# A change to a kernel

A Trainium2 kernel in raw Bass. Each change is traced through the code before it is run; then its result is given, and at the end why.

## The inputs

From the reference program:

~~~python
D_MODEL = 1024
BATCH = 1
SEQ = 512
DEPTH = 2
DEC_BATCH = 8
DEC_SEQ = 1
PAST_LEN = 2048
PAGE_SIZE = 128
MIX_HALF = D_MODEL // 2
SC_WIDTH = MIX_HALF
SC_K = 3
GLA_HEADS = 4
GLA_DV = MIX_HALF // GLA_HEADS
GLA_DK = GLA_DV // 2
GLA_RANK = 16
GLA_TAU = 16.0
GLA_CHUNK = 16
FOX_HEADS = 8
FOX_HD = MIX_HALF // FOX_HEADS
Q_BLOCK = 128
FOX_BIAS_LO = 3.0
FOX_BIAS_HI = 12.0
CF_WIDTH = MIX_HALF
CF_K = 31
D_FF = ((8 * D_MODEL + 3 * 256 - 1) // (3 * 256)) * 256
DN_ALPHA = (2 * DEPTH) ** 0.25
DN_BETA = (8 * DEPTH) ** -0.25
EPS = 1e-5
AB_SPLITS = (SC_WIDTH, SC_WIDTH, SC_WIDTH, GLA_HEADS * GLA_DK, GLA_HEADS * GLA_DK, GLA_HEADS * GLA_DV, GLA_HEADS * GLA_DV, GLA_RANK)
CD_SPLITS = (FOX_HEADS * FOX_HD, FOX_HEADS * FOX_HD, FOX_HEADS * FOX_HD, FOX_HEADS, CF_WIDTH, CF_WIDTH)
F32 = jnp.float32
kernel_name = 'hybrid_conv_gla_fox_conformer_step'
~~~

The reference program's inputs, by name, type and shape:

~~~text
x_prompt: float32 [1, 512, 1024]
x_sample: float32 [8, 1, 1024]
state_conv_a: float32 [8, 2, 512]
state_gla: float32 [8, 4, 64, 128]
cache_k: float32 [160, 128, 8, 64]
cache_v: float32 [160, 128, 8, 64]
cache_logf: float32 [160, 128, 8]
state_conv_d: float32 [8, 30, 512]
page_table: int32 [8, 16]
ab_w_in: float32 [1024, 3088]
ab_conv_w: float32 [3, 512]
gla_w_gate2: float32 [16, 256]
gla_b_gate: float32 [256]
gla_norm_g: float32 [128]
ab_w_out: float32 [1024, 1024]
cd_w_in: float32 [1024, 2568]
fox_b_f: float32 [8]
cf_conv_w: float32 [31, 512]
cf_conv_b: float32 [512]
cf_ln_g: float32 [512]
cf_ln_b: float32 [512]
cd_w_out: float32 [1024, 1024]
ffn_w_in: float32 [2, 1024, 5632]
ffn_w_out: float32 [2, 2816, 1024]
ln_g: float32 [2, 2, 1024]
ln_b: float32 [2, 2, 1024]
~~~

## The kernel

This version passes the check below. Parts that the changes do not touch are left out, as marked.

~~~python
from contextlib import ExitStack
import numpy as np
import concourse.bass as bass
from concourse import mybir
F32 = mybir.dt.float32
F32R = mybir.dt.float32r
BF16 = mybir.dt.bfloat16
I32 = mybir.dt.int32
ALU = mybir.AluOpType
ACT = mybir.ActivationFunctionType
AX = mybir.AxisListType.X
P = 128
D = 1024
KD = D // P
TP = 512
TS = 8
T = TP + TS
HT = T // 2
NB = 8
# ... lines 20 to 27 left out
CENTERED = (3, 4, 0, 5, 1, 6, 2, 7)
NEG = -1e30
GC = TP // P
# ... lines 31 to 35 left out
TILES_AB = 24
TILES_CD = 20
AB_V, AB_Q, AB_K, AB_CG, AB_HV, AB_BG, AB_G = 0, 4, 6, 8, 12, 16, 20
CD_Q, CD_K, CD_V, CD_GATE, CD_A = 0, 4, 8, 12, 16
_PARAMS = [("ln_g", 32), ("ln_b", 32), ("conv_a", 12), ("conv_d", 124), ("cf_b", 4), ("cf_g", 4), ("cf_lb", 4),
           ("b_gate", 2), ("norm_g", 1), ("b_f", 1), ("w_gate2", 256), ("w_r", 128), ("w_f", 320)]
# ... lines 42 to 46 left out
CONST_AT = {"ident": 0, "ones": 128, "later": 256, "scan": 384, "pick": 896, "causal": 904}
CONST_COLS = 904 + 128
IMASK_COLS = LEVELS * 64 + 128
def bass_hybrid_step(nc, A, O):
    with ExitStack() as ctx:
# ... lines 52 to 54 left out
        def sem(name):
            return ctx.enter_context(nc.semaphore(name))
        TB = T * 4
        x = at("x", [P, KD, T], 0)
        o_xs = KD * TB
        xh = at("xh", [P, KD, T], o_xs, F32R)
        xl = at("xl", [P, KD, T], o_xs + KD * TB, F32R)
# ... lines 62 to 78 left out
        table = keep("table", [1, NB * PAGES], I32)
# ... lines 80 to 83 left out
        conv_a_state = keep("conv_a_state", [P, 4, TS, 2])
        tap_t = at("tap_t", [P, 4 - DVE_TILES, TP], small[0])
        o_lf_pages = small[0]
        lf_pages = keep("lf_pages", [P, PAGES, NB, 8])
        qblk = keep("qblk", [P, 4, NB, 2])
# ... lines 89 to 91 left out
        small_c = keep("small_c", [P, 64])
        small_d = keep("small_d", [P, 64])
        tiny = keep("tiny", [P, 16])
# ... lines 95 to 97 left out
        def par_of(name, w):
            return par[:, PARAM_AT[name]:PARAM_AT[name] + w]
        ident = con[:, 0:128]
# ... lines 101 to 110 left out
        pj = at("pj", [P, TILES_AB, T], o_z)
        o_g = o_z + TILES_AB * TB
        attn = at("attn", [P, GC * 4, P], o_g)
        vtok = at("vtok", [P, GC, 512], o_g + 8192)
        gla_o = at("gla_o", [P, 4, T], o_g + 24576)
        gla_s0 = at("gla_s0", [P, NB, 2, P], o_g + 24576 + 8320)
        assert 24576 + 8320 + 8192 + TILES_AB * TB <= zone
        kwtok = at("kwtok", [P, GC, 256], o_xs)
        gla_s = at("gla_s", [P, GC, 2, P], o_xs + 4096)
        gla_kv = at("gla_kv", [P, NB, 2, P], o_z + AB_V * TB)
# ... lines 121 to 128 left out
        vsam = at("vsam", [NB, 512], o_rstd)
# ... lines 130 to 140 left out
        s_all = at("s_all", [P, NB, 8, PAGES + 1], o_k + 32768)
        decay = at("decay", [P, NB, 8, PAGES], o_k + 32768 + 4352)
        ext_d = at("ext_d", [P, 4, TS, 31], o_k + 32768 + 8448)
        prod_d = at("prod_d", [P, 4, TS, 31], o_xs + 8192)
        vtok2 = at("vtok2", [P, GC, 512], o_xs)
# ... lines 146 to 150 left out
        v_st = [at(f"v_st{i}", [P, GC, P], o) for i, o in enumerate((o_xs + 18432, o_gate_t + TB))]
# ... lines 152 to 159 left out
        ps = ctx.enter_context(nc.psum_tensor("ps", [P, 8, 512], F32))
# ... lines 161 to 168 left out
        x_hi = sem("x_hi")
        x_split = sem("x_split")
        acc_free = [sem(f"acc_free{i}") for i in range(2)]
# ... lines 172 to 190 left out
        hid_hi = sem("hid_hi")
        hid_split = sem("hid_split")
        out_sent = sem("out_sent")
        y_sent = sem("y_sent")
        logf_sent = sem("logf_sent")
        r_sum, r_copied, z_sum, z_pre, z_log, log_a = (sem(n) for n in ("r_sum", "r_copied", "z_sum", "z_pre", "z_log", "log_a"))
        v_turned, v_tok = sem("v_turned"), sem("v_tok")
        lv_diff, lv_exp, lv_qk, lv_scores, lv_kept = (sem(n) for n in ("lv_diff", "lv_exp", "lv_qk", "lv_scores", "lv_kept"))
# ... lines 199 to 206 stand in the diff
        f_sum, f_pre, f_log, f_done, later_in, later_sum, decay_ready, rows_used, q_staged, ks_copied, kt_done, p_staged, v_masked = (
            sem(n) for n in ("f_sum", "f_pre", "f_log", "f_done", "later_in", "later_sum", "decay_ready", "rows_used", "q_staged", "ks_copied",
                          "kt_done", "p_staged", "v_masked"))
        fox_staged, s_ready, neg_max, exp_done, p_ready, p_turned, pt_copied, pv_done, o_evac = (
            sem(n) for n in ("fox_staged", "s_ready", "neg_max", "exp_done", "p_ready", "p_turned", "pt_copied", "pv_done", "o_evac"))
        self_in, self_sum = sem("self_in"), sem("self_sum")
        page_in = [sem(f"page_in{i}") for i in range(4)]
        lf_in = sem("lf_in")
# ... lines 215 to 230 left out
        def _(sp):
# ... lines 232 to 246 left out
            sp.dma_start(conv_a_state[:], A["conv_a_state"]).then_inc(state_in, 16)
            sp.dma_start(gla_s0[:], A["gla_state"]).then_inc(state_in, 16)
# ... lines 249 to 253 left out
            with sp.Fori(0, NB) as i:
# ... lines 255 to 262 left out
            with sp.Fori(NB, 11) as i:
# ... lines 264 to 293 left out
            with sp.Fori(1, NB) as b:
# ... lines 295 to 305 left out
        def _(act):
            own = [0]
            def link(ins):
                own[0] += 1
                ins.then_inc(act_own, 1)
                act.wait_ge(act_own, own[0])
            act.wait_ge(par_in, 32)
            nc.scalar.activation(ident_b[:], ident, ACT.Copy)
            nc.scalar.activation(causal_b[:], con[:, 904:1032], ACT.Copy).then_inc(setup, 1)
            act.wait_ge(setup, 2)
            act.sem_inc(exp_done, 2)
            act.sem_inc(pt_copied, 2)
            act.sem_inc(ks_copied, 2)
# ... lines 319 to 322 left out
            def next_rounded(name, i, j, last):
                s = PH[name][0]
                b = BLOCKS.get(name, KD)
                if last and j >= 4 - SPLIT:
# ... lines 327 to 359 left out
            def split_rows(src, k):
                nc.scalar.activation(xh[:, k, :], src, ACT.Copy).then_inc(x_hi, 1)
            def normalise_d():
                g, b = par_of("cf_g", 4), par_of("cf_lb", 4)
# ... lines 364 to 388 left out
            def normalise_x(idx, split):
# ... lines 390 to 393 left out
                for k in range(KD + 1):
# ... lines 395 to 398 left out
                    if k > 0 and split:
                        act.wait_ge(ln_out, base + k)
                        split_rows(x[:, k - 1, :], k - 1)
            def gate_up(name):
                s, _, _, _ = PH[name]
                m0 = 0 if name == "f0_in" else 22
                def tile(i, j):
                    m = i * 2 + j // 2
                    act.wait_ge(slot_used, i * 4 + (SPLIT + s + j + 1))
                    if j % 2 == 0:
# ... lines 409 to 411 left out
                        nc.scalar.sem_inc(acc_free[0], 1)
# ... lines 413 to 419 left out
            for k in range(KD):
                act.wait_ge(x_in, 32)
                split_rows(x[:, k, :], k)
# ... lines 423 to 426 left out
            def linear_attention(i):
                if i == 0:
                    act.wait_ge(z_sum, 1)
                    for t in range(2):
                        last = nc.scalar.activation(halves(zpre[:, t, :]), ps[:, 4 + 2 * t:6 + 2 * t, 0:HT], ACT.Identity,
                                                    bias=par[:, PARAM_AT["b_gate"] + t:PARAM_AT["b_gate"] + t + 1])
                    link(last)
# ... lines 434 to 436 left out
                elif i == 1:
                    act.wait_ge(v_turned, 1)
                    for c in range(GC):
                        last = nc.scalar.activation(vtok[:, c, :], ps[:, 4 + c, :], ACT.Copy)
                    last.then_inc(v_tok, 1)
                    act.wait_ge(log_a, 1)
                    nc.scalar.activation(tiny[:].rearrange("p (a b) -> p a b", a=2), loga[:, :, TP:T], ACT.Exp).then_inc(sam_decay, 1)
                    level_exps(range(4))
                elif i == 2:
                    act.wait_ge(vsam_turned, 1)
                    nc.scalar.activation(vsam[:], ps[0:NB, 7, :], ACT.Copy).then_inc(vsam_copied, 1)
# ... lines 448 to 454 left out
                else:
                    for j in range(2):
                        act.wait_ge(acc_free[j], TILES_AB // 2 + 1)
                    nc.scalar.activation(pj[:, AB_G:AB_G + 4, :], pj[:, AB_G:AB_G + 4, :], ACT.Silu).then_inc(g_silu, 1)
            product("ab_in", behind=linear_attention)
            act.wait_ge(kw_turned, 1)
            for c in range(GC):
                last = nc.scalar.activation(kwtok[:, c, :], ps[:, 4 + c // 2, 256 * (c % 2):256 * (c % 2) + 256], ACT.Copy)
            last.then_inc(kw_tok, 1)
            for c in range(GC):
                act.wait_ge(o_sum, c + 1)
                nc.scalar.activation(gla_o[:, :, P * c:P * c + P].rearrange("p (a c) t -> p c a t", c=2),
                                     ps[:, 2 * (c % 2):2 * (c % 2) + 2, 0:256].rearrange("p c (a t) -> p c a t", a=2),
                                     ACT.Copy).then_inc(o_copied, 1)
            act.wait_ge(sam_o, 1)
            link(nc.scalar.activation(gla_o[:, :, TP:T].rearrange("p (a c) b -> p c a b", c=2),
                                      ps[:, 0:2, 0:2 * TS].rearrange("p c (a b) -> p c a b", a=2), ACT.Copy))
            act.wait_ge(o_copied, GC)
            nc.scalar.activation(rms_sq[:], gla_o[:], ACT.Square).then_inc(rms_squared, 1)
            act.wait_ge(rms_eps, 1)
# ... lines 475 to 484 stand in the diff
            product_and_squares("f0_out", 1)
            normalise_x(1, True)
            def forget_gates():
                act.wait_ge(f_sum, 1)
                link(nc.scalar.activation(halves(frow[0][:]), ps[0:40, 4:6, 0:HT], ACT.Identity,
                                          bias=par[0:40, PARAM_AT["b_f"]:PARAM_AT["b_f"] + 1]))
                link(nc.scalar.activation(frow[1][:], frow[0][:], ACT.Abs))
# ... lines 492 to 502 left out
            for c in range(GC):
                last = nc.scalar.activation(vtok2[:, c, :], ps[:, c, :], ACT.Copy)
            last.then_inc(v_tok, 1)
            act.wait_ge(acc_free[1], PH["cd_in"][2] // 2 + 10 + 1)
            act.wait_ge(acc_free[0], PH["cd_in"][2] // 2 + 10 + 1)
# ... lines 508 to 510 left out
            def exps(i, u):
# ... lines 512 to 515 left out
                nc.scalar.activation(prob[:, u % 2, 0:P * (tt + 1)], ps[:, u % 2, 0:P * (tt + 1)], ACT.Exp,
                                     bias=tiny[:, u % 2:u % 2 + 1], accum_out=tiny[:, 2 + u % 2:3 + u % 2]).then_inc(exp_done, 1)
# ... lines 518 to 524 left out
            def stage(hp, at_):
                i, one = hp
                pair = i * 2 + one
                if at_ == 1:
                    nc.scalar.activation(q_st[one][:], pj2[:, bass.ds(pair, 1), 0:TP].rearrange("p o n -> p (o n)"),
                                         ACT.Copy, scale=64 ** -0.5)
                elif at_ == 0:
                    nc.scalar.activation(k_st[one][:, 0:TP], pj2[:, bass.ds(pair + CD_K, 1), 0:TP].rearrange("p o n -> p (o n)"),
                                         ACT.Copy)
                elif at_ in (2, 3):
                    h2 = at_ - 2
                    nc.scalar.activation(hsel[one][:, h2, :], hrow[:], ACT.Copy, scale=pick[:, bass.ds(pair * 2 + h2, 1)])
# ... lines 537 to 541 left out
            with act.Fori(0, 2) as i:
                act.wait_ge(pv_done, i * 16 + 2)
                for part in range(5):
                    stage((i, 0), part)
# ... lines 546 to 560 left out
            for k in range(KD):
                split_rows(pj2[:, k if k < 4 else CD_GATE + k - 4, :], k)
# ... lines 563 to 569 left out
        def _(pool):
            def rest(n, j, b):
                pool.wait_ge(w_rounded, n + 1)
                nc.gpsimd.tensor_tensor(wl[:, j % SPLIT, 0:b * P], raw[:, j, 0:b * P],
                                        wh[:, j % SPLIT, 0:b * P].bitcast(F32), ALU.subtract).then_inc(w_rest, 1)
            def next_rest(name, i, j, last):
                s = PH[name][0]
                b = BLOCKS.get(name, KD)
                if last and j >= 4 - SPLIT:
# ... lines 579 to 599 left out
            def hidden(name):
                m0 = 0 if name == "f0_in" else 22
                def tile(i, j):
                    if j % 2 == 1:
                        m = i * 2 + j // 2
                        pool.wait_ge(hid_hi, m0 + m + 1)
                        nc.gpsimd.tensor_tensor(hl[:, bass.ds(m, 1), :].rearrange("p o n -> p (o n)"), hid_t[:],
                                                hh[:, bass.ds(m, 1), :].rearrange("p o n -> p (o n)").bitcast(F32),
                                                ALU.subtract).then_inc(hid_split, 1)
                return tile
            def x_rest(lo):
                for k in range(KD):
                    pool.wait_ge(x_hi, lo + k + 1)
                    nc.gpsimd.tensor_tensor(xl[:, k, :], x[:, k, :], xh[:, k, :].bitcast(F32), ALU.subtract).then_inc(x_split, 1)
            nc.gpsimd.memset(zeros[:], 0.0)
            nc.gpsimd.memset(eps_c[:], EPS).then_inc(setup, 1)
            pool.sem_inc(hid_split, 1)
# ... lines 617 to 623 left out
            pool.wait_ge(conv_a_ready, 1)
            pool.dma_start(O["conv_a_p"], pj[:, AB_CG:AB_CG + 4, TP - 2:TP]).then_inc(out_sent, 16)
            pool.dma_start(O["conv_a_s"], conv_a_state[:]).then_inc(out_sent, 16)
            pool.wait_ge(state_c, GC)
            pool.dma_start(O["gla_p"], gla_s[:, GC - 1]).then_inc(out_sent, 16)
            pool.wait_ge(sam_state, 1)
            pool.dma_start(O["gla_s"], gla_s0[:]).then_inc(out_sent, 16)
# ... lines 631 to 636 left out
            pool.wait_ge(acc_free[1], PH["cd_in"][2] // 2 + 10 + 1)
            pool.wait_ge(acc_free[0], PH["cd_in"][2] // 2 + 10 + 1)
# ... lines 639 to 643 left out
            wd = par_of("conv_d", 4 * CF_TAPS).rearrange("p (t j) -> p t j", j=CF_TAPS)
# ... lines 645 to 648 left out
            with pool.Fori(1, CF_TAPS) as j:
                pool.wait_ge(pool_tap, j * POOL_TILES)
                for t in range(DVE_TILES, 4):
                    nc.gpsimd.tensor_tensor(tap_t[:, t - DVE_TILES, :], upad[:, t, bass.ds(j, TP)],
                                            wd[:, t, bass.ds(j, 1)].to_broadcast([P, TP]), ALU.mult).then_inc(tap_product, 1)
                pool.wait_ge(tap_product, j * POOL_TILES)
                for t in range(DVE_TILES, 4):
                    nc.gpsimd.tensor_tensor(pj2[:, CD_GATE + t, 0:TP], pj2[:, CD_GATE + t, 0:TP], tap_t[:, t - DVE_TILES, :],
                                            ALU.add).then_inc(pool_tap, 1)
# ... lines 658 to 665 left out
        def _(pe):
            pe.sem_inc(slot_used, SPLIT)
            pe.sem_inc(p_turned, 2)
            pe.sem_inc(pv_done, 2)
            pe.sem_inc(pages_free, 4)
            pe.sem_inc(pv_all, 1)
# ... lines 672 to 677 left out
            def product(name, split=None, idx=None, behind_first=None, behind_tile=None, behind_body=None):
                s, slots, t, _ = PH[name]
                def body(i, first_slots=False, behind=None):
                    for j in range(4):
                        n = s + i * 4 + j
                        pe.wait_ge(w_rest, n + 1)
                        if name in BLOCKS:
                            par2, tile, first, lastk = j // 2, t // 2 + i, j % 2 == 0, j % 2 == 1
                            if first:
                                pe.wait_ge(acc_free[par2], tile + 1)
# ... lines 688 to 693 left out
                        else:
                            pe.wait_ge(acc_free[j % 2], t // 2 + i * 2 + j // 2 + 1)
                            out = [ps[:, 2 * (j % 2) + h, 0:HT] for h in range(2)]
                            for k in range(KD):
                                if first_slots and j == 0:
                                    pe.wait_ge(x_split, split + k + 1)
                                mm = three(out, j % 2, k, k, xh, xl, k == 0, k == KD - 1)
# ... lines 701 to 767 left out
            def level_scores(l):
# ... lines 769 to 772 left out
                for u in range(GC * 4):
                    h2, hp, c = u % 2, u // 2 % 2, u // 4
                    r0, place = 64 * h2, 2 * c + hp
                    rows = qk[l % 2][r0:r0 + 64, hp, P * c:P * c + P]
                    bank = 4 + 2 * (l % 2) + h2
# ... lines 778 to 781 left out
            def diagonal_scores(part):
                pe.wait_ge(lv_kept, LEVELS - 1 + part)
                for u in range(8):
                    h2, hp, c = u % 2, u // 2 % 2, 2 * part + u // 4
                    r0, place = 64 * h2, 2 * (c % 2) + hp
                    bank = (4 + 2 * ((LEVELS + part) % 2)) + h2
                    mm = nc.tensor.matmul(ps[:, bank, P * place:P * place + P],
                                          pj[r0:r0 + 64, AB_K + hp, P * c:P * c + P],
                                          pj[r0:r0 + 64, AB_Q + hp, P * c:P * c + P], start=True, stop=True)
                mm.then_inc(lv_scores, 1)
            def linear_attention(i):
# ... lines 793 to 800 left out
                elif i == 1:
                    pe.wait_ge(z_log, 1)
                    for j in range(2):
                        pe.wait_ge(acc_free[j], 2 + 1)
                    for c in range(GC):
                        for h in range(4):
                            mm = nc.tensor.transpose(ps[:, 4 + c, P * h:P * h + P], pj[:, AB_V + h, P * c:P * c + P], ident)
                    mm.then_inc(v_turned, 1)
                elif i == 2:
                    pe.wait_ge(v_tok, 1)
                    for h in range(4):
                        mm = nc.tensor.transpose(ps[0:NB, 7, P * h:P * h + P], pj[:, AB_V + h, TP:T], ident)
                    mm.then_inc(vsam_turned, 1)
                    level_scores(0)
                    pe.wait_ge(vsam_copied, 1)
                    level_scores(1)
                elif i <= 4:
                    level_scores(2 * i - 4)
                    level_scores(2 * i - 3)
                else:
                    level_scores(6)
# ... lines 822 to 827 stand in the diff
                for hp in range(2):
# ... lines 829 to 834 stand in the diff
                for hp in range(2):
# ... lines 836 to 841 stand in the diff
                if c >= 2:
                    pe.wait_ge(o_copied, c - 1)
                for h in range(4):
                    r0, hp = 64 * (h % 2), h // 2
                    out = ps[:, 2 * (c % 2) + h % 2, P * hp:P * hp + P]
                    mm = nc.tensor.matmul(out, vtok[:, c, P * h:P * h + P], attn[:, 8 * (h % 2) + 2 * c + hp, :], start=True, stop=c == 0)
                    if c > 0:
# ... lines 849 to 862 stand in the diff
                for h in range(4):
                    r0, hp = 64 * (h % 2), h // 2
                    mm = nc.tensor.matmul(ps[:, h % 2, TS * hp + b:TS * hp + b + 1], gla_s0[r0:r0 + 64, b, hp, :],
                                          pj[r0:r0 + 64, AB_Q + hp, TP + b:TP + b + 1], start=True, stop=True)
            mm.then_inc(sam_o, 1)
            pe.wait_ge(rms_squared, 1)
            for h in range(4):
                for c in range(GC):
                    nc.tensor.matmul(ps[:, 5, GC * h + c:GC * h + c + 1], rms_sq[:, h, P * c:P * c + P], ones[:, 0:1],
                                     start=True, stop=True)
                mm = nc.tensor.matmul(ps[0:TS, 5, 16 + h:17 + h], rms_sq[:, h, TP:T], ones[:, 0:1], start=True, stop=True)
            mm.then_inc(rms_sum, 1)
            pe.wait_ge(rms_root, 1)
# ... lines 876 to 884 stand in the diff
            sums(0)
            product("f0_in", split=2 * KD)
            product("f0_out", idx=1)
            sums(1)
            def forget_logits():
                for h in range(2):
                    for k in range(KD):
                        a = PARAM_AT["w_f"] + 40 * k
# ... lines 893 to 895 left out
            def turn_scores(b):
                pe.wait_ge(ks_copied, b + 3)
                pe.wait_ge(s_ready_all, b)
                for s in range(4):
                    mm = nc.tensor.transpose(ps[:, 6, P * s:P * s + P], score_rows[:, P * s:P * s + P], ident)
                mm.then_inc(kt_done, 1)
            def key_slots(i, j, first):
# ... lines 903 to 921 left out
                if first and j == 1:
                    pe.wait_ge(later_in, 1)
                    for h in range(2):
# ... lines 925 to 929 left out
                        mm = nc.tensor.matmul(out.rearrange("p (g n) -> p g n", g=8), ones[0:8, :],
                                              small_b[0:8, None, :].to_broadcast([8, 8, 64]), start=False, stop=True)
                    mm.then_inc(later_sum, 1)
            product("cd_in", split=3 * KD, behind_first=forget_logits, behind_tile=key_slots)
            turn_scores(NB - 1)
            pe.wait_ge(acc_free[0], PH["cd_in"][2] // 2 + 10 + 1)
            pe.wait_ge(acc_free[1], PH["cd_in"][2] // 2 + 10 + 1)
            for c in range(GC):
                for h in range(4):
                    mm = nc.tensor.transpose(ps[:, c, P * h:P * h + P], pj2[:, CD_V + h, P * c:P * c + P], ident)
# ... lines 940 to 943 left out
            nc.tensor.transpose(ps[0:64, 5, 0:P], small_a[:], ident).then_inc(m_turned, 1)
# ... lines 945 to 947 left out
            nc.tensor.matmul(ps[:, 7, 0:64], ones, small_c[:], start=True, stop=True).then_inc(l_sum, 1)
            nc.tensor.matmul(ps[:, 6, 64:128], ones[0:1, :], s_all[0:1, :, :, PAGES].rearrange("p b h -> p (b h)"),
                             start=True, stop=True).then_inc(self_cast, 1)
            def scores(i, u):
                one, h2, tt = u // 8, u // 4 % 2, u % 4
                r0, w = 64 * h2, P * (tt + 1)
# ... lines 954 to 958 left out
                nc.tensor.matmul(out, grow[:, P * tt:P * tt + P], hsel[one][:, h2, 0:w], start=False, stop=False)
                nc.tensor.matmul(ps[:, u % 2, P * tt:w], ident_b[:], causal_b[:], start=False, stop=True).then_inc(s_ready, 1)
            def turned(i, u):
# ... lines 962 to 964 left out
                for c in range(u % 4 + 1):
                    mm = nc.tensor.transpose(ps[:, 2 + u % 2, P * c:P * c + P], prob[:, u % 2, P * c:P * c + P], ident)
                mm.then_inc(p_turned, 1)
            def outputs(i, u):
                one, h2, tt = u // 8, u // 4 % 2, u % 4
                r0 = 64 * h2
# ... lines 971 to 1013 left out
        def _(dve):
            own = [0]
            V = nc.vector
            def link(ins):
                own[0] += 1
                ins.then_inc(dve_own, 1)
                dve.wait_ge(dve_own, own[0])
            for free in (acc_free[0], acc_free[1], hid_ready, o_evac):
                dve.sem_inc(free, 1)
            def acc(j):
                return ps[:, 2 * (j % 2):2 * (j % 2) + 2, 0:HT]
            def copy_tile(name, dst, m, j):
                dve.wait_ge(slot_used, m + (SPLIT + PH[name][0] + 1))
                V.tensor_copy(dst[:, bass.ds(m, 1), :].rearrange("p o (h n) -> p (o h) n", h=2), acc(j))\
                    .then_inc(acc_free[j % 2], 1)
# ... lines 1029 to 1032 left out
            def residual_and_center(name, idx):
                s, slots, t, tiles = PH[name]
                j, base = LN_OF[idx], LN_BASE[idx]
                def add_squares(i):
# ... lines 1037 to 1039 left out
                    V.tensor_tensor(gate_t[:], gate_t[:], hid_t[:], ALU.add).then_inc(ln_added, 1)
                done = 0
                for m in range(tiles):
                    dve.wait_ge(slot_used, SPLIT + s + (m + 1) * slots // tiles)
                    V.scalar_tensor_tensor(out=halves(x[:, m, :]), in0=halves(x[:, m, :]), scalar=ALPHA, in1=acc(m),
                                           op0=ALU.mult, op1=ALU.add).then_inc(acc_free[m % 2], 1)
                    if m > 0:
                        dve.wait_ge(acc_free[m % 2], (t + m) // 2 + 2)
                    if m == 1:
                        dve.wait_ge(acc_free[0], t // 2 + 2)
                        link(V.tensor_tensor(rstd[:], x[:, 0, :], x[:, 1, :], ALU.add))
                    elif m == 2:
                        V.tensor_tensor(rstd[:], rstd[:], x[:, 2, :], ALU.add).then_inc(ln_first, 1)
                    elif m == 4:
                        dve.wait_ge(acc_free[1], (t + 3) // 2 + 2)
                        dve.wait_ge(ln_guess, j + 1)
                    if m >= 4:
                        first = done
                        while done < (3, 5, 7, 8)[m - 4]:
                            k = CENTERED[done]
                            V.scalar_tensor_tensor(out=halves(x[:, k, :]), in0=ps[:, 4:6, 0:HT], scalar=-1.0 / (P * GUESS),
                                                   in1=halves(x[:, k, :]), op0=ALU.mult, op1=ALU.add).then_inc(ln_centered, 1)
                            done += 1
                        if m < 7:
                            dve.wait_ge(ln_centered, base + done)
                            if m == 4:
                                link(V.tensor_tensor(rstd[:], x[:, CENTERED[0], :], x[:, CENTERED[1], :], ALU.add))
                                first = 2
                            for i in range(first, done):
                                last = V.tensor_tensor(rstd[:], rstd[:], x[:, CENTERED[i], :], ALU.add)
                                if i == 6:
                                    last.then_inc(ln_part, 1)
                                else:
                                    link(last)
                            for i in range(max(first, 1) if m > 4 else 1, done):
                                add_squares(i)
            def normalise_x(idx):
# ... lines 1077 to 1080 left out
                def center(k):
                    return V.scalar_tensor_tensor(out=halves(x[:, k, :]), in0=ps[:, 6:8, 0:HT], scalar=-1.0 / D,
                                                  in1=halves(x[:, k, :]), op0=ALU.mult, op1=ALU.add)
                center(0)
                dve.wait_ge(ln_var, idx + 1)
                V.scalar_tensor_tensor(out=halves(rstd[:]), in0=ps[:, 4:6, 0:HT], scalar=1.0 / D, in1=halves(rstd[:]),
                                       op0=ALU.mult, op1=ALU.subtract).then_inc(ln_veps, 1)
                for k in range(1, KD):
                    last = center(k)
                dve.wait_ge(ln_std, idx + 1)
                link(last)
# ... lines 1092 to 1094 left out
            def rest_rows(src, lo):
                for k in range(KD):
                    dve.wait_ge(x_hi, lo + k + 1)
                    V.tensor_tensor(xl[:, k, :], src(k), xh[:, k, :].bitcast(F32), ALU.subtract).then_inc(x_split, 1)
            def normalise_d():
# ... lines 1100 to 1103 left out
                for k in range(n):
                    V.scalar_tensor_tensor(out=halves(src(k)), in0=ps[:, 4:6, 0:HT], scalar=-1.0 / (P * n),
                                           in1=halves(src(k)), op0=ALU.mult, op1=ALU.add).then_inc(ln_centered, 1)
# ... lines 1107 to 1115 left out
            def hidden(name):
                s, _, _, _ = PH[name]
                m0 = 0 if name == "f0_in" else 22
                with dve.Fori(0, 22) as m:
# ... lines 1120 to 1124 left out
                    dve.sem_inc(acc_free[1], 1)
# ... lines 1126 to 1128 left out
            rest_rows(x_rows, 0)
            dve.wait_ge(r_sum, 1)
            V.tensor_copy(halves(r_t[:]), ps[0:16, 4:6, 0:HT]).then_inc(r_copied, 1)
            copy_tiles("ab_in", pj, 0, 4)
            dve.wait_ge(par_in, 32)
            dve.wait_ge(z_log, 1)
            link(V.scalar_tensor_tensor(out=loga[:], in0=zpre[:], scalar=0.0, in1=zexp[:], op0=ALU.min, op1=ALU.subtract))
            V.tensor_scalar(loga[:], loga[:], 1.0 / 16.0, None, ALU.mult).then_inc(log_a, 1)
            dve.wait_ge(log_a, 1)
            for t in range(2):
                last = V.tensor_tensor_scan(gcum[:, t, :], scan_on, loga[:, t, 0:TP], 0.0, ALU.mult, ALU.add)
            link(last)
            copy_tiles("ab_in", pj, 4, 8)
            dve.wait_ge(acc_free[0], 4 + 1)
            dve.wait_ge(acc_free[1], 4 + 1)
            link(V.tensor_scalar(pj[:, AB_Q:AB_Q + 2, :], pj[:, AB_Q:AB_Q + 2, :], 64 ** -0.5, None, ALU.mult))
            dve.wait_ge(state_in, 64)
            def level_diff(l):
# ... lines 1147 to 1149 left out
                mid = g[:, :, half - 1:half].to_broadcast([P, 2 * TP // (2 * half), half])
                V.tensor_tensor(d[:, :, half:], g[:, :, half:], mid, ALU.subtract)
                V.tensor_tensor(d[:, :, 0:half], mid, g[:, :, 0:half], ALU.subtract).then_inc(lv_diff, 1)
            def level_qk(l):
# ... lines 1154 to 1157 left out
                q, k = by_block(pj[:, AB_Q:AB_Q + 2, 0:TP]), by_block(pj[:, AB_K:AB_K + 2, 0:TP])
# ... lines 1159 to 1163 left out
            def level_keep(l):
# ... lines 1165 to 1169 left out
                mask = imask[:, None, 64 * l:64 * l + 64].to_broadcast([P, 16, 64]).rearrange("p u (n b) -> p u n b", b=half)
# ... lines 1171 to 1184 left out
            U, Y = AB_CG, AB_HV
            wa = par_of("conv_a", 12).rearrange("p (t j) -> p t j", j=3)
            def conv_a(part):
                if part == 0:
                    link(V.tensor_tensor(pj[:, U:U + 4, :], pj[:, U:U + 4, :], pj[:, Y:Y + 4, :], ALU.mult))
                elif part == 1:
                    for t in range(4):
                        last = V.tensor_scalar(pj[:, Y + t, :], pj[:, U + t, :], wa[:, t, 2:3], None, ALU.mult)
                    link(last)
                else:
                    s = part - 1
                    for t in range(4):
                        V.scalar_tensor_tensor(out=pj[:, Y + t, s:TP], in0=pj[:, U + t, 0:TP - s], scalar=wa[:, t, 2 - s:3 - s],
                                               in1=pj[:, Y + t, s:TP], op0=ALU.mult, op1=ALU.add)
                        last = V.scalar_tensor_tensor(out=pj[:, Y + t, TP:T], in0=conv_a_state[:, t, :, 2 - s],
                                                      scalar=wa[:, t, 2 - s:3 - s], in1=pj[:, Y + t, TP:T],
                                                      op0=ALU.mult, op1=ALU.add)
                    link(last)
            for i in range(2, 6):
                for j in range(4):
                    copy_tile("ab_in", pj, 4 * i + j, j)
                    if i == 5:
                        conv_a(j)
                l = 2 * i - 4
                level_keep(l)
# ... lines 1210 to 1215 stand in the diff
                if i == 2:
                    next_diff(l + 5)
                if i == 4:
                    dve.wait_ge(lv_qk, LEVELS)
                    V.tensor_tensor(gdiff[:, 0].rearrange("p t (n b) -> p (t n) b", b=P),
                                    g4[:, :, P - 1:P].to_broadcast([P, 8, P]), g4, ALU.subtract).then_inc(kw_diff, 1)
            dve.wait_ge(kw_exp, 1)
            V.tensor_tensor(qk[0][:], pj[:, AB_K:AB_K + 2, 0:TP], gdiff[:, 0], ALU.mult)
            V.tensor_tensor(qk[1][:], pj[:, AB_Q:AB_Q + 2, 0:TP], gdiff[:, 1], ALU.mult).then_inc(kw_ready, 1)
            for part in range(2):
                bank = 4 + 2 * ((LEVELS + part) % 2)
                dve.wait_ge(lv_scores, LEVELS + part + 1)
                dve.wait_ge(lv_kept, LEVELS + part)
# ... lines 1229 to 1238 stand in the diff
                    dve.wait_ge(state_c, c)
                for hp in range(2):
                    for h2 in range(2):
                        r = slice(64 * h2, 64 * h2 + 64)
                        src = ps[r, 4 + c, 256 * hp + P * h2:256 * hp + P * h2 + P]
                        if c == 0:
                            last = V.tensor_copy(gla_s[r, 0, hp, :], src)
                        else:
                            last = V.scalar_tensor_tensor(out=gla_s[r, c, hp, :], in0=gla_s[r, c - 1, hp, :],
# ... lines 1248 to 1279 stand in the diff
            residual_and_center("f0_out", 1)
            normalise_x(1)
            dve.wait_ge(lf_in, 16 * PAGES * NB)
            lfp = lf_pages[:].rearrange("p g b h -> p g (b h)")
            V.memset(lf_later[:, PAGES - 1, :], 0.0)
            link(V.tensor_copy(lf_later[:, PAGES - 2, :], lfp[:, PAGES - 1, :]))
            for g in range(PAGES - 3, -1, -1):
                link(V.tensor_tensor(lf_later[:, g, :], lf_later[:, g + 1, :], lfp[:, g + 1, :], ALU.add))
            copy_tiles("cd_in", pj2, 0, 4)
            for j in range(2):
                dve.wait_ge(acc_free[j], PH["cd_in"][2] // 2 + 2 + 1)
            for h2 in range(2):
                r = slice(64 * h2, 64 * h2 + 64)
                last = V.tensor_scalar(qblk[r, :, :, h2], pj2[r, CD_Q:CD_Q + 4, TP:T], 64 ** -0.5, None, ALU.mult)
            link(last)
# ... lines 1295 to 1302 left out
            link(V.tensor_scalar(t4, e, 1.0, None, ALU.add))
            link(V.scalar_tensor_tensor(out=t5, in0=t4, scalar=-1.0, in1=e, op0=ALU.add, op1=ALU.subtract))
            link(V.reciprocal(t4, t4))
            link(V.tensor_tensor(t5, t5, t4, ALU.mult))
            link(V.tensor_tensor(t5, t5, lf, ALU.subtract))
            link(V.scalar_tensor_tensor(out=lf, in0=z, scalar=0.0, in1=t5, op0=ALU.min, op1=ALU.add))
            dve.sem_inc(f_done, 1)
            link(V.tensor_tensor(small_b[0:8, :].rearrange("p (b h) -> p b h", h=8),
                                 lf[0:8, TP:T][:, :, None].to_broadcast([8, NB, 8]),
                                 ident[0:8, None, 0:8].to_broadcast([8, NB, 8]), ALU.mult))
            dve.sem_inc(later_in, 1)
            link(V.memset(t4[:, 0:TP], 1.0))
            V.tensor_tensor_scan(t5[:, 0:TP], t4[:, 0:TP], lf[:, 0:TP], 0.0, ALU.mult, ALU.add).then_inc(f_done, 1)
            def add_decay(b):
                dve.wait_ge(kt_done, b + 1)
                one = bass.ds(b, 1)
                V.tensor_tensor(s_all[:, one, :, 0:PAGES].rearrange("p o h (s g) -> p (o h) s g", s=4),
                                ps[:, 6, :].rearrange("p (s g c) -> p c s g", s=4, g=4)[:, 0:8],
                                decay[:, one].rearrange("p o h (s g) -> p (o h) s g", s=4), ALU.add).then_inc(s_ready_all, 1)
            def tiles_and_keys(i, first=False, last=False):
                for j in range(4):
# ... lines 1324 to 1331 left out
                    if (j == 1 and not first) or (j == 3 and not last):
# ... lines 1333 to 1336 left out
            tiles_and_keys(4, last=True)
            add_decay(NB - 1)
            a0 = PH["cd_in"][2] // 2 + 10 + 1
            dve.wait_ge(acc_free[0], a0)
            dve.wait_ge(acc_free[1], a0)
            V.tensor_tensor(small_a[:].rearrange("p (a b c) -> p a b c", a=4, b=NB), qblk[:],
                            pj2[:, CD_K:CD_K + 4, TP:T][:, :, :, None].to_broadcast([P, 4, NB, 2]), ALU.mult).then_inc(self_in, 1)
# ... lines 1344 to 1351 left out
            V.tensor_copy(s_all[0:1, :, :, PAGES].rearrange("p b (a c) -> p b a c", a=4),
                          ps[0:1, 5, 0:64].rearrange("p (a b c) -> p b a c", a=4, b=NB)).then_inc(s_ready_all, 1)
            dve.wait_ge(s_ready_all, NB + 1)
# ... lines 1355 to 1358 left out
            link(V.tensor_reduce(small_c[0:64, 0:1], ps[0:64, 5, 0:P], AX, ALU.max))
            V.tensor_scalar(small_b[0:64, :], ident[0:64, 0:64], small_c[0:64, 0:1], None, ALU.mult).then_inc(m_diag, 1)
            dve.wait_ge(m_cast, 1)
            V.tensor_tensor(sa, sa, ps[:, 6, 0:64][:, :, None].to_broadcast([P, 64, PAGES + 1]), ALU.subtract).then_inc(s_shifted, 1)
            dve.wait_ge(d_sig, 1)
            U = CD_GATE
            wd = par_of("conv_d", 4 * CF_TAPS).rearrange("p (t j) -> p t j", j=CF_TAPS)
            link(V.tensor_tensor(pj2[:, U:U + 4, :], pj2[:, U:U + 4, :], pj2[:, CD_A:CD_A + 4, :], ALU.mult))
            V.memset(upad[:, :, 0:U_PAD], 0.0)
            link(V.tensor_copy(upad[:, :, U_PAD:U_PAD + TP], pj2[:, U:U + 4, 0:TP]))
            dve.sem_inc(u_ready, 1)
            for t in range(DVE_TILES):
                V.tensor_scalar(pj2[:, U + t, 0:TP], upad[:, t, 0:TP], wd[:, t, 0:1], None, ALU.mult).then_inc(d_tap, 1)
            dve.wait_ge(p_all, 1)
            V.tensor_reduce(small_c[:], sa, AX, ALU.add).then_inc(l_part, 1)
# ... lines 1374 to 1376 left out
            def unit_max(i, u):
                tt = u % 4
                dve.wait_ge(s_ready, i * 16 + (u + 1))
                V.tensor_reduce(tiny[:, u % 2:u % 2 + 1], ps[:, u % 2, 0:P * (tt + 1)], AX, ALU.max, negate=True).then_inc(neg_max, 1)
# ... lines 1381 to 1389 left out
            with dve.Fori(0, 2) as i:
# ... lines 1391 to 1393 left out
                for u in range(16):
                    tt = u % 4
                    dve.wait_ge(exp_done, i * 16 + (u + 3))
                    V.reciprocal(tiny[:, 4 + u % 2:5 + u % 2], tiny[:, 2 + u % 2:3 + u % 2]).then_inc(dve_own, 1)
                    dve.wait_ge(dve_own, i * 16 + (o0 + u + 1))
                    V.tensor_scalar(prob[:, u % 2, 0:P * (tt + 1)], prob[:, u % 2, 0:P * (tt + 1)],
                                    tiny[:, 4 + u % 2:5 + u % 2], None, ALU.mult).then_inc(p_ready, 1)
                    if u < 15:
                        unit_max(i, u + 1)
                    if u > 0:
                        j = i * TAPS + u
                        dve.wait_ge(d_tap, DVE_TILES * u + i * (DVE_TILES * TAPS))
                        for t in range(DVE_TILES):
                            V.scalar_tensor_tensor(out=pj2[:, U + t, 0:TP], in0=upad[:, t, bass.ds(j, TP)],
                                                   scalar=wd[:, t, bass.ds(j, 1)], in1=pj2[:, U + t, 0:TP],
                                                   op0=ALU.mult, op1=ALU.add).then_inc(d_tap, 1)
                    if tt == 3:
# ... lines 1411 to 1413 left out
                        V.tensor_tensor(v_rows[:].rearrange("p (h d) -> p h d", h=8),
                                        ps[:, 5 + 2 * (b % 2), :].rearrange("p (h d) -> p h d", h=8),
                                        pick[:, :, None].to_broadcast([P, 8, 64]), ALU.mult).then_inc(v_masked, 1)
# ... lines 1417 to 1423 left out
            link(V.tensor_copy(ext_d[:, :, :, CF_TAPS - 1], pj2[:, U:U + 4, TP:T]))
            link(V.tensor_tensor(prod_d[:], ext_d[:], wd[:, :, None, :].to_broadcast([P, 4, TS, CF_TAPS]), ALU.mult))
            V.tensor_reduce(pj2[:, U:U + 4, TP:T], prod_d[:], AX, ALU.add).then_inc(d_u, 1)
            dve.wait_ge(self_cast, 1)
            dve.wait_ge(pv_all, NB + 1)
            for h2 in range(2):
                r = slice(64 * h2, 64 * h2 + 64)
                def of(ap):
                    return ap.rearrange("p (b a c) -> p a b c", b=NB, a=4)[:, :, :, h2]
# ... lines 1433 to 1435 left out
                link(V.tensor_tensor(acc_o, acc_o, past, ALU.add))
                last = V.tensor_tensor(pj2[r, CD_Q:CD_Q + 4, TP:T], acc_o, of(small_d[r, :]), ALU.mult)
            last.then_inc(y_cd, 1)
            normalise_d()
            rest_rows(lambda k: pj2[:, k if k < 4 else CD_GATE + k - 4, :], 4 * KD)
# ... lines 1441 to 1452 left out
_OUTS = {
    "y": (P, KD, T), "conv_a_p": (P, 4, 2), "conv_a_s": (P, 4, TS, 2), "gla_p": (P, 2, P), "gla_s": (P, NB, 2, P),
# ... lines 1455 to 1561 left out
~~~

## The check

Each version is built for the chip and then run in the instruction-level simulator with its race detector on. The run must end, and the outputs must be finite and agree with the reference within bounds. A version can fail by a data race, a semaphore race, a deadlock, NaN or inf, wrong values, a read of memory that it has not written, or a refusal by the build. The simulator fills memory that was never written with NaN and refuses most reads of bytes that still belong to an earlier tile.

## Change 1, to the kernel above

~~~diff
--- before.py
+++ after.py
@@ -199,8 +199,8 @@
         attn_zero = sem("attn_zero")
         kw_diff, kw_exp, kw_ready, kw_turned, kw_tok = (sem(n) for n in ("kw_diff", "kw_exp", "kw_ready", "kw_turned", "kw_tok"))
         kv_sum, state_c, o_sum, o_copied = (sem(n) for n in ("kv_sum", "state_c", "o_sum", "o_copied"))
-        sam_decay, vsam_turned, vsam_copied, vb_sum, vb_used, sam_state, sam_o = (
-            sem(n) for n in ("sam_decay", "vsam_turned", "vsam_copied", "vb_sum", "vb_used", "sam_state", "sam_o"))
+        sam_decay, sam_decayed, vsam_turned, vsam_copied, vb_sum, vb_used, sam_state, sam_o = (
+            sem(n) for n in ("sam_decay", "sam_decayed", "vsam_turned", "vsam_copied", "vb_sum", "vb_used", "sam_state", "sam_o"))
         rms_squared, rms_sum, rms_eps, rms_std, rms_root, rms_cast, g_silu, conv_y, y_ab = (
             sem(n) for n in ("rms_squared", "rms_sum", "rms_eps", "rms_std", "rms_root", "rms_cast", "g_silu", "conv_y", "y_ab"))
         conv_a_ready = sem("conv_a_ready")
@@ -475,10 +475,11 @@
             nc.scalar.activation(small_c[:, 0:20], small_c[:, 0:20], ACT.Sqrt).then_inc(rms_std, 1)
             act.wait_ge(out_sent, 16 * OUT_AB)
             act.wait_ge(conv_y, 1)
-            for k in range(KD):
-                if k == 4:
-                    act.wait_ge(y_ab, 1)
-                split_rows(pj[:, AB_HV + k, :] if k < 4 else gla_o[:, k - 4, :], k)
+            for k in range(4):
+                split_rows(pj[:, AB_HV + k, :], k)
+            for h in range(4):
+                act.wait_ge(y_ab, h + 1)
+                split_rows(gla_o[:, h, :], 4 + h)
             product_and_squares("ab_out", 0)
             normalise_x(0, True)
             product("f0_in", gate_up("f0_in"))
@@ -822,6 +823,14 @@
                     for part in range(2):
                         diagonal_scores(part)
             product("ab_in", split=0, behind_body=linear_attention)
+            def sample_values(part):
+                for b in range(4 * part, 4 * part + 4):
+                    mm = nc.tensor.matmul(ps[:, b % 4, :], ident[0:NB, b:b + 1].to_broadcast([NB, P]), vsam[:],
+                                          start=True, stop=True)
+                mm.then_inc(vb_sum, 1)
+            for j in range(2):
+                pe.wait_ge(acc_free[j], TILES_AB // 2 + 1)
+            sample_values(0)
             pe.wait_ge(kw_ready, 1)
             pe.wait_ge(lv_kept, LEVELS + 2)
             for c in range(GC):
@@ -829,6 +838,8 @@
                     mm = nc.tensor.transpose(ps[:, 4 + c // 2, 256 * (c % 2) + P * hp:256 * (c % 2) + P * hp + P],
                                              qk[0][:, hp, P * c:P * c + P], ident)
             mm.then_inc(kw_turned, 1)
+            pe.wait_ge(vb_used, 1)
+            sample_values(1)
             pe.wait_ge(kw_tok, 1)
             pe.wait_ge(v_tok, 1)
             for c in range(GC):
@@ -836,6 +847,7 @@
                     mm = nc.tensor.matmul(ps[:, 4 + c, 256 * hp:256 * hp + 256], kwtok[:, c, P * hp:P * hp + P],
                                           vtok[:, c, 256 * hp:256 * hp + 256], start=True, stop=True)
                 mm.then_inc(kv_sum, 1)
+            pe.wait_ge(vb_used, 2)
             for c in range(GC):
                 if c > 0:
                     pe.wait_ge(state_c, c)
@@ -849,14 +861,6 @@
                         mm = nc.tensor.matmul(out, gla_s[r0:r0 + 64, c - 1, hp, :],
                                               qk[1][r0:r0 + 64, hp, P * c:P * c + P], start=False, stop=True)
                 mm.then_inc(o_sum, 1)
-            pe.wait_ge(state_c, GC)
-            for b in range(NB):
-                if b == 4:
-                    pe.wait_ge(vb_used, 1)
-                mm = nc.tensor.matmul(ps[:, 4 + b % 4, :], ident[0:NB, b:b + 1].to_broadcast([NB, P]), vsam[:],
-                                      start=True, stop=True)
-                if b % 4 == 3:
-                    mm.then_inc(vb_sum, 1)
             pe.wait_ge(sam_state, 1)
             pe.wait_ge(o_copied, GC - 1)
             for b in range(NB):
@@ -876,9 +880,9 @@
             for h in range(4):
                 for c in range(GC):
                     at_ = GC * h + c
-                    nc.tensor.matmul(ps[:, h, P * c:P * c + P], small_c[:, at_:at_ + 1].to_broadcast([P, P]), ident,
+                    nc.tensor.matmul(ps[:, 4 + h, P * c:P * c + P], small_c[:, at_:at_ + 1].to_broadcast([P, P]), ident,
                                      start=True, stop=True)
-                mm = nc.tensor.matmul(ps[:, 4, TS * h:TS * h + TS], small_c[0:TS, 16 + h:17 + h].to_broadcast([TS, P]),
+                mm = nc.tensor.matmul(ps[:, 3, TS * h:TS * h + TS], small_c[0:TS, 16 + h:17 + h].to_broadcast([TS, P]),
                                       ident[0:TS, 0:TS], start=True, stop=True)
             mm.then_inc(rms_cast, 1)
             product("ab_out", split=KD, idx=0)
@@ -1210,6 +1214,11 @@
                 if i < 5:
                     level_qk(l + 2)
                     level_keep(l + 1)
+                if i == 3:
+                    dve.wait_ge(sam_decay, 1)
+                    V.tensor_tensor(gla_s0[:], gla_s0[:],
+                                    tiny[:].rearrange("p (a b) -> p b a", a=2)[:, :, :, None].to_broadcast([P, NB, 2, P]),
+                                    ALU.mult).then_inc(sam_decayed, 1)
                 if i < 4:
                     level_qk(l + 3)
                     next_diff(l + 4)
@@ -1229,10 +1238,14 @@
                 V.copy_predicated(attn[:].rearrange("p (h u) t -> p h u t", h=2)[:, :, 4 * part:4 * part + 4, :],
                                   imask[:, None, None, 64 * LEVELS:64 * LEVELS + P].to_broadcast([P, 2, 4, P]),
                                   ps[:, bank:bank + 2, :].rearrange("p k (u t) -> p k u t", u=4)).then_inc(lv_kept, 1)
-            V.tensor_copy(conv_a_state[:, :, :, 0], conv_a_state[:, :, :, 1])
-            V.tensor_tensor(pj[:, Y:Y + 4, :], pj[:, Y:Y + 4, :], pj[:, AB_BG:AB_BG + 4, :], ALU.mult).then_inc(conv_y, 1)
-            link(V.memset(small_c[:, 0:20], 1.0))
-            V.tensor_copy(conv_a_state[:, :, :, 1], pj[:, U:U + 4, TP:T]).then_inc(conv_a_ready, 1)
+            for b in range(NB):
+                dve.wait_ge(vb_sum, b // 4 + 1)
+                for h2 in range(2):
+                    r = slice(64 * h2, 64 * h2 + 64)
+                    last = V.tensor_tensor(gla_kv[r, b], ps[r, b % 4, :].rearrange("p (a c v) -> p a c v", a=2, c=2)[:, :, h2, :],
+                                           pj[r, AB_K:AB_K + 2, TP + b:TP + b + 1].to_broadcast([64, 2, P]), ALU.mult)
+                if b % 4 == 3:
+                    last.then_inc(vb_used, 1)
             for c in range(GC):
                 dve.wait_ge(kv_sum, c + 1)
                 if c > 0:
@@ -1248,32 +1261,33 @@
                                                           scalar=gdiff[r, 1, hp, P * c + P - 1:P * c + P], in1=src,
                                                           op0=ALU.mult, op1=ALU.add)
                 last.then_inc(state_c, 1)
-            dve.wait_ge(sam_decay, 1)
-            for b in range(NB):
-                dve.wait_ge(vb_sum, b // 4 + 1)
-                for h2 in range(2):
-                    r = slice(64 * h2, 64 * h2 + 64)
-                    last = V.tensor_tensor(gla_kv[r, b], ps[r, 4 + b % 4, :].rearrange("p (a c v) -> p a c v", a=2, c=2)[:, :, h2, :],
-                                           pj[r, AB_K:AB_K + 2, TP + b:TP + b + 1].to_broadcast([64, 2, P]), ALU.mult)
-                if b == 3:
-                    last.then_inc(vb_used, 1)
-            link(last)
-            link(V.tensor_tensor(gla_s0[:], gla_s0[:],
-                                 tiny[:].rearrange("p (a b) -> p b a", a=2)[:, :, :, None].to_broadcast([P, NB, 2, P]), ALU.mult))
-            V.tensor_tensor(gla_s0[:], gla_s0[:], gla_kv[:], ALU.add).then_inc(sam_state, 1)
+            dve.wait_ge(sam_decayed, 1)
+            dve.wait_ge(vb_used, 2)
+            link(V.tensor_tensor(gla_s0[:], gla_s0[:], gla_kv[:], ALU.add))
+            dve.sem_inc(sam_state, 1)
+            V.tensor_copy(conv_a_state[:, :, :, 0], conv_a_state[:, :, :, 1])
+            V.tensor_tensor(pj[:, Y:Y + 4, :], pj[:, Y:Y + 4, :], pj[:, AB_BG:AB_BG + 4, :], ALU.mult).then_inc(conv_y, 1)
+            link(V.memset(small_c[:, 0:20], 1.0))
+            V.tensor_copy(conv_a_state[:, :, :, 1], pj[:, U:U + 4, TP:T]).then_inc(conv_a_ready, 1)
             dve.wait_ge(rms_sum, 1)
             V.tensor_scalar(small_c[:, 0:16], ps[:, 5, 0:16], 1.0 / P, EPS, ALU.mult, ALU.add)
             V.tensor_scalar(small_c[0:TS, 16:20], ps[0:TS, 5, 16:20], 1.0 / P, EPS, ALU.mult, ALU.add).then_inc(rms_eps, 1)
             dve.wait_ge(rms_std, 1)
             V.reciprocal(small_c[:, 0:20], small_c[:, 0:20]).then_inc(rms_root, 1)
+            dve.wait_ge(g_silu, 1)
+            link(V.tensor_tensor(gla_o[:], gla_o[:], pj[:, AB_G:AB_G + 4, :], ALU.mult))
+            for k in range(4):
+                dve.wait_ge(x_hi, KD + k + 1)
+                V.tensor_tensor(xl[:, k, :], pj[:, AB_HV + k, :], xh[:, k, :].bitcast(F32), ALU.subtract).then_inc(x_split, 1)
             dve.wait_ge(rms_cast, 1)
-            V.scalar_tensor_tensor(out=gla_o[:, :, 0:TP], in0=gla_o[:, :, 0:TP], scalar=par_of("norm_g", 1), in1=ps[:, 0:4, :],
-                                   op0=ALU.mult, op1=ALU.mult)
-            link(V.scalar_tensor_tensor(out=gla_o[:, :, TP:T], in0=gla_o[:, :, TP:T], scalar=par_of("norm_g", 1),
-                                        in1=ps[:, 4, 0:4 * TS].rearrange("p (h b) -> p h b", h=4), op0=ALU.mult, op1=ALU.mult))
-            dve.wait_ge(g_silu, 1)
-            V.tensor_tensor(gla_o[:], gla_o[:], pj[:, AB_G:AB_G + 4, :], ALU.mult).then_inc(y_ab, 1)
-            rest_rows(lambda k: pj[:, AB_HV + k, :] if k < 4 else gla_o[:, k - 4, :], KD)
+            V.scalar_tensor_tensor(out=gla_o[:, :, TP:T], in0=gla_o[:, :, TP:T], scalar=par_of("norm_g", 1),
+                                   in1=ps[:, 3, 0:4 * TS].rearrange("p (h b) -> p h b", h=4), op0=ALU.mult, op1=ALU.mult)
+            for h in range(4):
+                V.scalar_tensor_tensor(out=gla_o[:, h, 0:TP], in0=gla_o[:, h, 0:TP], scalar=par_of("norm_g", 1), in1=ps[:, 4 + h, :],
+                                       op0=ALU.mult, op1=ALU.mult).then_inc(y_ab, 1)
+            for h in range(4):
+                dve.wait_ge(x_hi, KD + 5 + h)
+                V.tensor_tensor(xl[:, 4 + h, :], gla_o[:, h, :], xh[:, 4 + h, :].bitcast(F32), ALU.subtract).then_inc(x_split, 1)
             residual_and_center("ab_out", 0)
             normalise_x(0)
             hidden("f0_in")
~~~

### Trace

1. Hunks in order.
- Semaphore `sam_decayed` is added.
- ScalarE: the eight `split_rows` become four from `pj[:, AB_HV + k]` and four from `gla_o[:, h]`, each of the latter behind `y_ab >= h + 1`.
- TensorE: `sample_values(0)` (banks 0-3, `vb_sum`) comes after `product("ab_in")`, behind `acc_free[j] >= 13`. `sample_values(1)` comes after `kw_turned`, behind `vb_used >= 1`. `vb_used >= 2` stands before the `o_sum` loop. The old block on banks 4-7 and its `state_c >= GC` wait are removed.
- TensorE: `rms_cast` targets move from banks 0-3 and 4 to banks 4-7 and 3.
- VectorE: the decay of `gla_s0` moves to trip i == 3.
- VectorE: the `gla_kv` loop moves ahead of the state loop, and the conv block moves behind `sam_state`.
- VectorE tail: the silu multiply, four `xl` rows, the cast multiply per head (`y_ab`), then four more `xl` rows.

2. `sample_values(0)`: are banks 0-3 drained? `acc_free` starts at 1 and gains one per even or odd `copy_tile`; 24 tiles give 12 each, so 13 means every `ab_in` tile has been read. Its operand `vsam` was written by ScalarE with `vsam_copied`, and TensorE met `pe.wait_ge(vsam_copied, 1)` in trip 2. `vsam` lies on `o_rstd`, whose next printed writer is `residual_and_center`, much later. Closed.

3. `vb` handshake. VectorE at b=0 waits for `vb_sum >= 1` and reads banks 0,1,2,3. At b=3 the second half increments `vb_used` to 1. TensorE then overwrites banks 0-3 and raises `vb_sum` to 2. VectorE at b=4 waits for 4//4+1 = 2, and b=7 raises `vb_used` to 2. TensorE waits for 2 before `o_sum` c=0 writes banks 0,1. Every reuse is ordered.

4. Cycle check. Before the `gla_kv` loop, VectorE needs `kw_exp` and `lv_scores >= LEVELS + part + 1`; the diagonal scores are issued inside `product("ab_in")`, before any new wait. TensorE between the halves needs `kw_ready` and `lv_kept >= LEVELS + 2`, both raised by VectorE ahead of the loop. `sample_values(1)` precedes the `kw_tok` wait, and `kw_tok` needs only `kw_turned`. `kv_sum` follows on TensorE without needing anything from VectorE's state loop. No cycle.

5. PSUM at the same time: the `kw_turned` transposes use banks 4,5 while VectorE reads 0-3. ScalarE reads 4,5 for `kwtok` while `sample_values(1)` writes 0-3. The `kv_sum` matmuls write 4-7 after `kw_tok`. These are disjoint banks, so the collision rule of the Trainium skill's PSUM page is kept.

6. `gla_kv` aliases `pj[:, AB_V...]`: 8*2*128*4 = 8192 bytes inside four tiles of 2080 (8320 bytes). It is now written earlier. Can TensorE still be reading V? The readers are the transposes of `v_turned` and `vsam_turned`, both issued before `sample_values(0)`. The VectorE write waits for `vb_sum`, and matmuls complete in program order by the TensorE page. K sits at tiles 6,7, outside the alias.

7. Decay at i == 3. `tiny` is written by ScalarE with `sam_decay` in its trip 1, after `log_a`, which VectorE raised long before. `gla_s0` arrives under `state_in`; `dve.wait_ge(state_in, 64)` precedes the trips. Two other DMAs of that count are left out, yet this wait is the same one that covered the old read. The shape expression is unchanged. The later add waits for `sam_decayed >= 1` and `vb_used >= 2`, so both same-engine reads have a completion semaphore. `link` then waits for the add before `dve.sem_inc(sam_state, 1)`, so this sequencer increment does not run ahead of the data.

8. The removed `state_c >= GC` wait: what protects bank 7 and `gla_s` from later TensorE work? In the `o_sum` loop c=3 waits for `state_c >= 3`. The next writes into 4-7 are the rms sums in bank 5, after `sam_state`. VectorE raises `sam_state` after all four state updates. `o_sum` c=3 reads `gla_s[:, 2]`, covered by 3. The `sam_o` outputs in banks 0,1 wait for `o_copied >= 3`, which includes c=2, the last user of those banks. Closed.

9. Moved conv block. `conv_a` was linked in trip 5, so operands are complete. `memset(small_c[:, 0:20])` is still linked before the `rms_eps` writes, so partitions 8-127 of columns 16-19 stay defined. Pool waits for `conv_a_ready` before its DMA of `conv_a_s`, then for `state_c`, then for `sam_state`; all come from VectorE before any wait on `x_hi`.

10. `rms_cast` in 4-7 and 3. Bank 5 still holds the sums until VectorE reads them; `rms_root` follows those reads. Bank 3 last held `o_sum` c=3; ScalarE waited for `o_copied >= GC` before `rms_squared`, which TensorE awaited. All of columns 0-511 in banks 4-7 and 0-31 in bank 3 are written. Each write is `start=True, stop=True`, so nothing depends on older bits.

11. In-place silu multiply of `gla_o` before the cast: could ScalarE's Square still be reading? VectorE has passed `rms_sum`, which TensorE raised after `rms_squared`. `g_silu` is raised before ScalarE's `kw_turned` wait. The multiply is linked before the cast multiply. Product order changes only rounding.

12. Early `xl` rows. `x_hi` is 8 from the input; rows 0-3 wait for 9,10,11,12, and heads for 13,14,15,16. ScalarE supplies 9-12 after `out_sent` and `conv_y`, without `y_ab`, so VectorE's earlier wait is not circular on the printed lines. The lines around 631-636 and the value of `OUT_AB` are left out; the four printed output DMAs depend only on step 9's signals. If `rms_sq` shares the x split area, TensorE has finished reading it by `rms_sum`. Rows `xh` 0-3 alias `kwtok` and `gla_s` (8192 bytes); `out_sent` still guards the DMA read.

13. The riskiest point: `x_split` now reaches KD+4 before VectorE reads the cast. `ab_out` finds `acc_free` at 13 already (24//2+1), so nothing there holds it back. Slot j=0 writes `2*(0%2)+h`, banks 0 and 1, for k=0..3 while VectorE reads banks 3 and 4-7. That is disjoint. Slot j=1 writes banks 2,3, but only after slot 0 reached k=7 and waited for `x_split >= KD + 8`. VectorE raises that after the bank 3 read and all head reads. Had the cast stayed in banks 0-3 this would collide; the bank move removes it. `ab_out` has a contraction of 1024, eight blocks, and takes the KD branch as printed; `BLOCKS` itself is left out. The layernorm sums in 4-7 start from `ln_first`, later on VectorE.

14. `y_ab` per head: does head 0's signal cover `gla_o[:, 0, TP:T]`? That write precedes on the same in-order engine, and the increment is attached to a later instruction, as with `last.then_inc`. The sample write reads `ps[:, 3, 0:32]` as h,b, matching TS*h. VectorE's own read of `gla_o` goes through `y_ab`, ScalarE and `x_hi >= 13 + h`, which orders it.

15. Weighing: no printed line gives a race, a cycle or a wrong value. The riskiest access is `ab_out` starting on banks 0,1 during the cast read, closed by the moved `ps[:, 4 + h]` and `ps[:, 3]` targets and by slot 0's `x_split` waits. The remaining doubt is left-out aliases and `OUT_AB`. The forecast is a pass.

Verdict before the run: it passes the check (chance of passing: 87 in 100).

### Result

The version passed the check.

## Why change 1 passed

A near version failed with a data race:

~~~text
PsumBankConflict: PSUM bank conflict (core 0): DVE READ(ps) and the earlier PE WRITE(ps) both use PSUM bank 0, partitions 0-31, and nothing orders them: the earlier instruction is PE instruction #1451 and engine DVE is only synchronized with PE instructions through #1444.
Prior Instruction I-5482 :  PE Matmult wait:S[x_split]>=10 out=[dt.float32@ps_set:[[4096, 128], [1, 260]]] in=[dt.float32r@xh_50_set+520:[[4160, 128], [1, 260]], dt.float32r@wh_53_set+128:[[2816, 128], [1, 128]]] start_tensor_calc=False stop_tensor_calc=False tile_size=(128, 128) tile_position=(0, 0) 
[cut]
~~~

From that version to this one:

~~~diff
--- before.py
+++ after.py
@@ -881,7 +881,7 @@
                 for c in range(GC):
                     at_ = GC * h + c
-                    nc.tensor.matmul(ps[:, h, P * c:P * c + P], small_c[:, at_:at_ + 1].to_broadcast([P, P]), ident,
+                    nc.tensor.matmul(ps[:, 4 + h, P * c:P * c + P], small_c[:, at_:at_ + 1].to_broadcast([P, P]), ident,
                                      start=True, stop=True)
-                mm = nc.tensor.matmul(ps[:, 4, TS * h:TS * h + TS], small_c[0:TS, 16 + h:17 + h].to_broadcast([TS, P]),
+                mm = nc.tensor.matmul(ps[:, 3, TS * h:TS * h + TS], small_c[0:TS, 16 + h:17 + h].to_broadcast([TS, P]),
                                       ident[0:TS, 0:TS], start=True, stop=True)
             mm.then_inc(rms_cast, 1)
@@ -1282,7 +1282,7 @@
             dve.wait_ge(rms_cast, 1)
             V.scalar_tensor_tensor(out=gla_o[:, :, TP:T], in0=gla_o[:, :, TP:T], scalar=par_of("norm_g", 1),
-                                   in1=ps[:, 4, 0:4 * TS].rearrange("p (h b) -> p h b", h=4), op0=ALU.mult, op1=ALU.mult)
+                                   in1=ps[:, 3, 0:4 * TS].rearrange("p (h b) -> p h b", h=4), op0=ALU.mult, op1=ALU.mult)
             for h in range(4):
-                V.scalar_tensor_tensor(out=gla_o[:, h, 0:TP], in0=gla_o[:, h, 0:TP], scalar=par_of("norm_g", 1), in1=ps[:, h, :],
+                V.scalar_tensor_tensor(out=gla_o[:, h, 0:TP], in0=gla_o[:, h, 0:TP], scalar=par_of("norm_g", 1), in1=ps[:, 4 + h, :],
                                        op0=ALU.mult, op1=ALU.mult).then_inc(y_ab, 1)
             for h in range(4):
~~~

The easiest place to break is the overlap of the `rms_cast` read with the start of `ab_out`. VectorE now raises `x_split` for four `pj` rows before `dve.wait_ge(rms_cast, 1)`, so it reaches 8 + 4 = 12. TensorE waits for `split + k + 1`, which is 9 to 12 for k = 0 to 3. `acc_free` is already 13, so slot j = 0 may write banks 0 and 1 while VectorE still reads the cast.

The cast therefore has to avoid these banks: `ps[:, 4 + h, ...]` and `ps[:, 3, ...]` do so. Slot j = 1 writes banks 2 and 3, but comes after slot 0's k = 7, which waits for 16. VectorE raises that only after every cast read.

The near version kept the heads in banks 0-3. Its message names a PE matmul waiting `S[x_split]>=10` (k = 1), writing bank 0, against a DVE read of bank 0, with DVE synchronised only through PE #1444 and the write at #1451. The reader is likely head 0's `in1=ps[:, h, :]`, since the message does not print it.

The deciding rule, that two engines may not use one bank and quadrant unordered, comes from the message and the Trainium skill's PSUM page, which calls a real overlap a hardware error. A chip run is not run.

The trace in hindsight. Step 13 decided it: "Had the cast stayed in banks 0-3 this would collide" is what the near run shows, down to slot 0 and the early `x_split` counts. One phrase is false: step 9 says the output signals come "before any wait on `x_hi`", but `rest_rows(x_rows, 0)` waits for `x_hi` 1 to 8 earlier; they precede only the waits for 9 and up.

Step 12 rested on the left-out value of `OUT_AB` and on left-out Pool lines. Step 13 rested on the left-out `BLOCKS` and on left-out layernorm sums. The pass settles these for the simulator, and the message's `x_split` wait of 10 with `xh` at +520 confirms the KD branch.

To carry over. When operand rows are released to a following matmul product before an earlier PSUM result has been read, list the banks that product can write with the rows already released, and check that the pending read uses none of them.
